# A change to a kernel

A Trainium2 kernel in Tile. Each change is traced through the code before it is run; then its result is given, and at the end why.

## The inputs

From the reference program:

~~~python
D_MODEL = 1024
BATCH = 1
SEQ = 512
DEPTH = 2
N_EVEN = (DEPTH + 1) // 2
N_ODD = DEPTH // 2
POOL_WINDOWS = (2, 4, 8, 16)
POOL_GROUPS = 4
POOL_WIDTH = D_MODEL // 2
POOL_GDIM = POOL_WIDTH // POOL_GROUPS
SGU_GROUPS = 4
SGU_WIDTH = D_MODEL // 2
SGU_GDIM = SGU_WIDTH // SGU_GROUPS
SGU_CHUNK = 128
EVEN_IN = POOL_WIDTH + 2 * SGU_WIDTH
EVEN_MIX = POOL_WIDTH + SGU_WIDTH
NSA_HEADS = 8
NSA_KV_GROUPS = 2
NSA_HPG = NSA_HEADS // NSA_KV_GROUPS
NSA_HEAD_DIM = 64
NSA_WIDTH = NSA_HEADS * NSA_HEAD_DIM
NSA_KV_WIDTH = NSA_KV_GROUPS * NSA_HEAD_DIM
CMP_BLOCK = 32
CMP_STRIDE = 16
CMP_HIDDEN = 128
SEL_BLOCK = 64
SEL_TOPK = 16
WINDOW = 512
Q_BLOCK = 128
FORCE_SCORE = 1.0e4
ROPE_THETA = 500000.0
ROPE_DIM = NSA_HEAD_DIM // 4
RET_HEADS = 4
RET_HEAD_DIM = 128
RET_WIDTH = RET_HEADS * RET_HEAD_DIM
RET_CHUNK = 128
RET_THETA = 10000.0
ODD_IN = NSA_WIDTH + 6 * NSA_KV_WIDTH + 3 * NSA_HEADS + 4 * RET_WIDTH
ODD_MIX = NSA_WIDTH + RET_WIDTH
NEG_INF = -1.0e30
SEG = 128
def setup_inputs(seed=0):
    out = dict(first_inputs(seed))
    for name, value in second_inputs(seed + 1).items():
        if name != "x":
            out[name + "_2"] = value
    return out
def setup_inputs(seed=0):
    import zlib
    import numpy as np
    out = dict(_drawn_inputs(seed))
    spreads = {}
    factors = {'ev_sgu_ln_b': 4.5,
     'od_cmp_k_pos': 8.0,
     'attn_norm_2': 3.878,
     'out_norm_dil_2': 5.611,
     'out_norm_fox_2': 5.974,
     'ffn_norm_2': 7.216,
     'b_router_group_2': 8.0,
     'b_router_expert_2': 8.0,
     'final_norm_2': 2.728}
    for name, (base, spread) in spreads.items():
        noise = np.random.default_rng([zlib.crc32(name.encode()), seed]).standard_normal(out[name].shape)
        drawn = base * np.exp(spread * noise) if base else spread * noise
        out[name] = __import__('jax').numpy.asarray(drawn.astype(out[name].dtype))
    for name, factor in factors.items():
        out[name] = (out[name] * factor).astype(out[name].dtype)
    return out
~~~

## The kernel

This version passes the check below. Parts that the changes do not touch are left out, as marked.

~~~python
import contextlib
import math
import numpy as np
import concourse.bass as bass
import concourse.tile as tile
from concourse import mybir
from concourse.bass import ds
from concourse.masks import make_identity
F32 = mybir.dt.float32
F32R = mybir.dt.float32r
BF16 = mybir.dt.bfloat16
I32 = mybir.dt.int32
U32 = mybir.dt.uint32
# ... lines 14 to 16 left out
PSUM = bass.MemoryType.PSUM
DRAM = bass.MemoryType.DRAM
P = 128
T = 512
NT = T // P
D = 1024
KD = D // P
FF = 2816
NEG = -1.0e30
HALF = (slice(0, 512), slice(512, 1024))
NE = 32
CAP = 64
def shape_constants():
# ... lines 30 to 33 left out
    for g, w in enumerate((2, 4, 8, 16)):
# ... lines 35 to 51 left out
    c["c_tok"] = np.concatenate([ind, zeta], axis=1).astype(f)
# ... lines 53 to 55 left out
    large = 16 + (np.log(d1 / f(16)) / f(math.log(2048 / 16)) * f(16)).astype(np.int32)
    bucket = np.where(dist < 16, dist, np.minimum(large, 31))
    mult = (dist <= 128).astype(int) + (dist % 4 == 0) + (dist % 16 == 0)
    oh = np.zeros((35, 640), f)
    for j in range(640):
        if dist[j] >= 0 and mult[j] > 0:
            oh[bucket[j], j] = 1.0
            if mult[j] > 1:
                oh[30 + mult[j], j] = 1.0
        else:
            oh[34, j] = 1.0
    c["c_bucket"] = oh
# ... lines 68 to 74 stand in the diff
def bcast(ap, parts, cols, offset=0):
    return bass.AP(tensor=ap.tensor, offset=ap.offset + offset, ap=[[0, parts], [1, cols]])
class Builder:
    def __init__(self, tc, A, out):
        self.tc, self.nc, self.A, self.out = tc, tc.nc, A, out
        self.n = 0
        self.open = []
    def pool(self, name, bufs=1, side=None, space=None):
        kw = dict(name=name, bufs=bufs, reuse_waits="tile")
        if side:
            kw["side"] = side
        if space is not None:
            kw["space"] = space
            if space == DRAM:
                kw.pop("reuse_waits")
        p = self.tc.alloc_tile_pool(**kw)
        self.open.append(p)
# ... lines 92 to 98 left out
    def uid(self, s):
        self.n += 1
        return f"{s}_{self.n}"
    def ps(self, tag="mm"):
        return self.psp.tile([P, 512], F32, tag=tag, name=self.uid(tag), bufs=self.psb[tag])
    def psum(self, **bufs):
        if self.psp is not None:
# ... lines 106 to 108 left out
    def t(self, pool, tag, shape, dt=F32, bufs=None):
        kw = {} if bufs is None else {"bufs": bufs}
        return pool.tile(shape, dt, tag=tag, name=self.uid(tag), **kw)
    def load_unit(self, parts):
        raw = self.t(self.wp, "raw", [P, 2048], F32, bufs=self.RAW)
        for off, a, b, src in parts:
            self.nc.sync.dma_start(raw[:, off:off + a * b].rearrange("p (a b) -> p a b", a=a), src)
        return raw
    def split_w(self, raw, n=2048):
        hi = self.t(self.wp, "whi", [P, 2048], F32R, bufs=self.HL)
        lo = self.t(self.wp, "wlo", [P, 2048], F32R, bufs=self.HL)
        with contextlib.ExitStack() as es:
            for ins in self.hold:
                es.enter_context(self.tc.issue_after(ins.ins))
            self.nc.scalar.activation(hi[:, :n], raw[:, :n], AF.Copy)
            self.nc.vector.tensor_tensor(lo[:, :n], raw[:, :n], hi[:, :n].bitcast(F32), op=ALU.subtract)
        return hi, lo
    def col_unit(self, w, c0, n=256):
        raw = self.load_unit([(0, KD, n, w[:, c0:c0 + n].rearrange("(k p) n -> p k n", p=P))])
        hi, lo = self.split_w(raw, KD * n)
        v = lambda z: z[:, :KD * n].rearrange("p (k n) -> p k n", k=KD)
        return v(hi), v(lo)
    def row_load(self, w, r0, c0=0, n=1024):
        k = 2048 // n
        return self.load_unit([(0, k, n, w[r0:r0 + k * P, c0:c0 + n].rearrange("(k p) n -> p k n", p=P))])
    def row_unit(self, w, r0, c0=0, n=1024, raw=None):
        k = 2048 // n
        hi, lo = self.split_w(self.row_load(w, r0, c0, n)) if raw is None else raw
        v = lambda z: z.rearrange("p (k n) -> p k n", k=k)
        return v(hi), v(lo)
    def mm3(self, out, l, r, first, last):
        mm = self.nc.tensor.matmul
        mm(out, l[0], r[0], start=first, stop=False)
        mm(out, l[0], r[1], start=False, stop=False)
        mm(out, l[1], r[0], start=False, stop=last)
    def rstd(self, ss, n, scale, eps, tag="rs"):
        r = self.t(self.sm, tag, [P, 2], F32, bufs=4)
        self.nc.gpsimd.tensor_scalar(r[:, :n], ss, scale, eps, op0=ALU.mult, op1=ALU.add)
        r2 = self.t(self.sm, tag + "2", [P, 2], F32, bufs=4)
        self.nc.gpsimd.tensor_tensor(r2[:, :n], r[:, :n], self.mhalf[:, :n], op=ALU.pow)
        return r2[:, :n]
    def gain(self, ap, off=0, bufs=2):
        g = self.t(self.bp, "gain", [P, D], F32, bufs=bufs)
        self.nc.sync.dma_start(g, bcast(ap, P, D, off))
        return g
    def to_T(self, src, tt, dst, kb0=0, n=None):
        nc = self.nc
        n = n or src.shape[-1] // P
        for j in range(0, n, 4):
            m = min(4, n - j)
            p = self.ps("tp")
            for i in range(m):
                nc.tensor.transpose(p[:, i * P:(i + 1) * P], src[:, (j + i) * P:(j + i + 1) * P], self.ident)
            pv = p[:, :m * P].rearrange("p (k n) -> p k n", k=m)
            h = dst[0][:, kb0 + j:kb0 + j + m, tt * P:(tt + 1) * P]
            l = dst[1][:, kb0 + j:kb0 + j + m, tt * P:(tt + 1) * P]
            a = nc.scalar.activation(h, pv, AF.Copy)
            b = nc.vector.tensor_tensor(l, pv, h.bitcast(F32), op=ALU.subtract)
        return a, b
    def mean_sq(self, ss, j, src, q=None):
        if q is None:
            q = self.t(self.bp, "sq", [P, 512], F32, bufs=2)
        self.nc.scalar.activation(q, src, AF.Square, scale=D ** -0.5, accum_out=ss[:, j:j + 1])
    def rstd_d(self, ss, tag):
        r = self.t(self.sm, tag, [P, 1], F32, bufs=4)
        self.nc.gpsimd.tensor_scalar(r, ss[:, 0:1], ss[:, 1:2], 1e-6, op0=ALU.add, op1=ALU.add)
        r2 = self.t(self.sm, tag + "2", [P, 1], F32, bufs=4)
        self.nc.gpsimd.tensor_tensor(r2, r, self.mhalf[:, 0:1], op=ALU.pow)
        return r2
    def pre_norm(self, tt, g, dst):
        nc = self.nc
        ss = self.t(self.sm, "ss", [P, 2], F32, bufs=4)
        h = self.t(self.bp, "hn", [P, D], F32, bufs=2)
        for j, c in enumerate(HALF):
            self.mean_sq(ss, j, self.x[:, tt, c])
# ... lines 184 to 191 stand in the diff
        self.nc.vector.tensor_tensor(m[:, HALF[j]], src, g[:, HALF[j]], op=ALU.mult)
    def post_norm(self, tt, m, ss):
        r = self.rstd_d(ss, "rp")
        for c in HALF:
            xs = self.x[:, tt, c]
            self.nc.vector.scalar_tensor_tensor(xs, m[:, c], r, xs, op0=ALU.mult, op1=ALU.add)
    def out_proj(self, w, act, part, finish, order):
        for hf in range(2):
            un = [self.row_unit(w, 512 * o, 512 * hf, 512) for o in order]
            piece = lambda p, tt, j, k: self.mm3(p, [a[:, k, tt * P:(tt + 1) * P] for a in act[order[j]]],
                                                 [z[:, k, :] for z in un[j]], j == 0 and k == 0, j == 1 and k == 3)
            if hf == 0:
                pv = [self.ps() for _ in range(NT)]
                for j in range(2):
                    for tt in range(NT):
                        for k in range(4):
                            piece(pv[tt], tt, j, k)
                for tt in range(NT):
                    part(tt, 0, pv[tt])
# ... lines 211 to 221 left out
    def ffn(self, layer, h, finish):
        nc = self.nc
        wg, wu, wd = (self.A[k][layer] for k in ("ffn_w_gate", "ffn_w_up", "ffn_w_down"))
        fp = self.pool("ffn")
        macc = self.t(fp, "macc", [P, NT, D])
        NCH = FF // 256
        pend = []
        def up(c):
            g = self.col_unit(wg, c * 256)
            u = self.col_unit(wu, c * 256)
            hh = self.t(fp, "hidh", [P, 2, T], F32R, bufs=3)
            hl = self.t(fp, "hidl", [P, 2, T], F32R, bufs=3)
            spans = [(0, 256), (256, 512)] if c == 0 else [(0, 512)]
            pg = [self.ps() for _ in range(2)]
            pu = [self.ps() for _ in range(2)]
            for a, b in spans:
                for (wt, pt) in ((g, pg), (u, pu)):
                    for f in range(2):
                        for k in range(KD):
                            self.mm3(pt[f][:, a:b], [z[:, k, f * P:(f + 1) * P] for z in wt],
                                     [z[:, k, a:b] for z in h], k == 0, k == KD - 1)
            for f in range(2):
                s = self.t(fp, "silu", [P, T], bufs=2)
                nc.scalar.activation(s, pg[f], AF.Silu)
                hf = self.t(fp, "hidf", [P, T], bufs=2)
                nc.vector.tensor_tensor(hf, pu[f], s, op=ALU.mult)
                nc.scalar.activation(hh[:, f, :], hf, AF.Copy)
                nc.vector.tensor_tensor(hl[:, f, :], hf, hh[:, f, :].bitcast(F32), op=ALU.subtract)
            return c, hh, hl
        def down(items, last):
            un = [self.row_unit(wd, c * 256) for c, _, _ in items]
            n = 2 * len(items)
            for tt in range(NT):
                halves = []
                for hf in range(2):
                    p = self.ps("px")
                    for k in range(n):
                        _, hh, hl = items[k // 2]
                        self.mm3(p, [z[:, k % 2, tt * P:(tt + 1) * P] for z in (hh, hl)],
                                 [z[:, k % 2, hf * 512:(hf + 1) * 512] for z in un[k // 2]], k == 0, k == n - 1)
                    m = macc[:, tt, hf * 512:(hf + 1) * 512]
                    if items[0][0] == 0:
                        nc.vector.tensor_copy(m, p)
                    else:
                        nc.vector.tensor_tensor(m, p, m, op=ALU.add)
                    halves.append(m)
                if last:
                    if tt:
                        finish(tt - 1, held)
                    held = halves
            if last:
                finish(NT - 1, held)
# ... lines 274 to 280 left out
    def even(self, h, mix):
        nc, A = self.nc, self.A
# ... lines 283 to 292 left out
        pw = self.t(ep, "pw", [P, 4, P])
# ... lines 294 to 299 left out
        pv = []
        for kh in range(2):
            hi, lo = self.row_unit(w, kh * 512, 1024, 512, None if kh else self.ahead)
            for tt in range(NT):
                if kh == 0:
                    pv.append(self.ps())
                for k in range(4):
                    kb = kh * 4 + k
                    self.mm3(pv[tt], [z[:, kb, tt * P:(tt + 1) * P] for z in h], [z[:, k, :] for z in (hi, lo)],
                             kb == 0, kb == KD - 1)
        for tt in range(NT):
# ... lines 311 to 321 left out
        p = self.ps("px")
# ... lines 323 to 325 left out
        nc.gpsimd.affine_select(wm, wm, pattern=[[0, 4], [1, P]], compare_op=ALU.is_ge, fill=0.0, base=0,
                                channel_multiplier=-1)
# ... lines 328 to 337 left out
            py = self.ps("px")
# ... lines 339 to 378 left out
                p = self.ps("tp")
# ... lines 380 to 389 left out
    def angles(self, pool, freq, n, name, half_sin):
# ... lines 391 to 399 left out
        for which, shift in ((0, 0.25), (1, 0.0)):
# ... lines 401 to 412 left out
            rv = r.rearrange("p (a b) -> p a b", a=NT)
# ... lines 414 to 420 left out
    def nat_proj(self, w, c0, n, h):
        pv = []
        for kh in range(2):
            raw = self.load_unit([(0, 4, n, w[kh * 512:(kh + 1) * 512, c0:c0 + n].rearrange("(k p) n -> p k n", p=P))])
            hl = [z[:, :4 * n].rearrange("p (k n) -> p k n", k=4) for z in self.split_w(raw, 4 * n)]
            for tt in range(NT):
                if kh == 0:
                    pv.append(self.ps())
                for k in range(4):
                    kb = kh * 4 + k
# ... lines 431 to 434 left out
        nc, A = self.nc, self.A
        self.tabs = self.pool("tabs", side="right")
        tp = self.pool("angtmp", side="right")
# ... lines 438 to 447 left out
    def odd_ret(self, h, mb):
        nc, A = self.nc, self.A
# ... lines 450 to 457 left out
        def two(c0, c1):
            pv = [self.ps() for _ in range(NT)]
# ... lines 460 to 466 left out
        def project(pr):
# ... lines 468 to 479 left out
            pv = two(1304 + o, 1816 + o)
# ... lines 481 to 489 left out
                tp = self.ps("tp")
# ... lines 491 to 497 left out
            pv = two(2328 + o, 2840 + o)
# ... lines 499 to 508 left out
                p = self.ps("px")
# ... lines 510 to 520 left out
                po = self.ps("px")
# ... lines 522 to 553 left out
    def nsa(self, np_, cp, h, mixp, mid):
        nc, A = self.nc, self.A
# ... lines 556 to 564 left out
        gate = self.t(np_, "gate", [P, NT, 24])
# ... lines 566 to 579 left out
        pv = self.nat_proj(w, 512, 512, h)
        for tt in range(NT):
# ... lines 582 to 586 left out
            tp = self.ps("tp")
            nc.tensor.transpose(tp[:, 0:P], n[:, 256:384], self.ident)
            for i in range(2):
                tq = self.ps("tp")
# ... lines 591 to 602 left out
        pv = self.nat_proj(w, 1024, 280, h)
        for tt in range(NT):
# ... lines 605 to 610 left out
            tp = self.ps("tp")
# ... lines 612 to 616 left out
        pv = self.nat_proj(w, 0, 512, h)
# ... lines 618 to 632 left out
            tp = self.ps("tp")
            nc.tensor.transpose(tp[:, 0:16], pos, self.ident[0:16, 0:16])
            nc.vector.tensor_copy(x2[i][:, 2, 0:32:2], tp[:, 0:16])
            ph.append(self.ps("px"))
# ... lines 637 to 643 left out
        for tt in range(NT):
# ... lines 645 to 649 left out
            tp = self.ps("tp")
# ... lines 651 to 662 left out
                pk = self.ps("px")
# ... lines 664 to 674 left out
                    pk = self.ps("px")
# ... lines 676 to 680 left out
        at = self.pool("att")
        o8 = lambda z: z.rearrange("p (a b) -> p a b", a=8)
        S = {}
        def compressed(qt):
            qs = slice(qt * P, (qt + 1) * P)
            st = {}
            def scores():
# ... lines 688 to 699 left out
                sm = self.t(at, "csm", [P, 8], bufs=2)
# ... lines 701 to 705 left out
            def turn():
                tp = self.ps("tp")
                for g in range(2):
                    nc.tensor.transpose(tp[:, g * P:(g + 1) * P],
                                        st["e"].rearrange("p a b -> p (a b)")[:, g * P:(g + 1) * P], self.ident)
                st["ct"] = ct = self.t(at, "ct", [P, 256])
                nc.scalar.activation(ct, tp[:, 0:256], AF.Copy)
            def values():
                S[qt] = o = self.t(at, "o", [P, 512], bufs=2)
                av = self.ps("px")
# ... lines 716 to 720 left out
        def selected(qt, br, b):
# ... lines 722 to 738 left out
            def turn():
                st["et"] = [self.keys_first(at, st["e"][g], nk, g) for g in range(2)]
            def values():
                if b == 0:
                    S[key].append(self.ps("px"))
# ... lines 744 to 769 left out
        self.hold = self.marks[-HOLD_N]
# ... lines 771 to 791 left out
        tp = self.ps("tp")
# ... lines 793 to 807 left out
        for kb in range(qt + 1):
# ... lines 809 to 814 left out
        po = self.ps("px")
# ... lines 816 to 818 left out
    def bias_rows(self):
        nc, A = self.nc, self.A
        bp = self.pool("bias", side="right")
# ... lines 822 to 834 left out
            p = self.ps("tp")
# ... lines 836 to 855 left out
    def halves(self, raw, n=2048, step=1024):
# ... lines 857 to 862 left out
    def pair_piece(self, pool, w, c0, b, h, sets):
# ... lines 864 to 867 left out
        def run(u):
# ... lines 869 to 872 left out
            for which in range(2):
# ... lines 874 to 878 left out
                rows = [slice(0, 64), slice(64, 128)]
# ... lines 880 to 916 left out
    def forget_piece(self, pool, w, h, box):
        nc, A = self.nc, self.A
        def load():
            return [self.load_unit([(0, KD, 8, w[:, 3072:3080].rearrange("(k p) n -> p k n", p=P))])]
        def run(u):
# ... lines 922 to 929 left out
            V, S, G = nc.vector, nc.scalar, nc.gpsimd
# ... lines 931 to 941 left out
            def turn():
                st["p"] = q = self.ps("tp")
                for tt in range(NT):
                    nc.tensor.transpose(q[:, 8 * tt:8 * tt + 8], row[:, tt * P:(tt + 1) * P], self.ident[0:8, 0:8])
                V.tensor_copy(x, q[:, 0:32])
# ... lines 947 to 987 left out
    def stream(self, pieces):
# ... lines 989 to 995 left out
        for n, (_, _, run, *at) in enumerate(pieces):
# ... lines 997 to 999 left out
            nxt, steps, more = None, [], n + 1 < len(pieces)
            for i, _ in enumerate(run(u)):
                if more and i >= at:
                    nxt, steps = split(n + 1)
# ... lines 1004 to 1009 left out
            if more:
                nxt, steps = split(n + 1)
# ... lines 1012 to 1014 left out
    def item(self, pool, b, qt, sets, v, bias, mask, o, S):
# ... lines 1016 to 1018 left out
        st = {}
# ... lines 1020 to 1036 left out
        def turn():
            st["et"] = [self.keys_first(pool, st["e"][i], nk, i) for i in range(2)]
        def values():
            if qt == 0:
                S[b] += (self.ps("px"),)
# ... lines 1042 to 1047 left out
        def back():
            _, _, a = S[b]
            rc = self.t(pool, "rc", [P, NT, 2], bufs=2)
            nc.vector.reciprocal(rc, S[b][0])
            po = self.ps("tp")
# ... lines 1053 to 1058 left out
    def second(self, h, src):
        nc, A = self.nc, self.A
# ... lines 1061 to 1064 left out
        at = self.pool("att2")
# ... lines 1066 to 1069 left out
        for tt, p in enumerate(self.nat_proj(w, 1024, 512, h)):
            nc.scalar.activation(v[:, tt, :], p, AF.Copy)
        vals[0].append(v)
        self.psum(mm=3, sc=2, tp=2, px=1)
# ... lines 1074 to 1121 left out
        for a in range(2):
            S, B = {}, {}
# ... lines 1124 to 1130 left out
        with self.tc.manual_schedule(engines={mybir.EngineType.PE, mybir.EngineType.DVE, mybir.EngineType.Activation}):
# ... lines 1132 to 1136 left out
            for n in range(len(items) + 3):
# ... lines 1138 to 1146 left out
                if n >= 3:
                    a, b, qt, _, _ = items[n - 3]
# ... lines 1149 to 1167 left out
                for m in (1, 2):
                    if n + m < len(items) and items[n + m][2] == 0:
                        a, b, _, _, B = items[n + m]
# ... lines 1171 to 1190 left out
        self.droom = [self.t(self.mixd, f"mixd{e}", [P, 2, D]) for e in range(2)]
# ... lines 1192 to 1194 left out
    def iota(self, pool, tag, n):
        i = self.t(pool, tag + "i", [P, n], I32)
        self.nc.gpsimd.iota(i, pattern=[[1, n]], base=0, channel_multiplier=0)
        f = self.t(pool, tag, [P, n])
        self.nc.vector.tensor_copy(f, i)
        return f
    def logits(self, h, rt, wr):
        nc = self.nc
        hT = self.t(rt, "hT", [P, KD, P])
        for j in range(2):
            p = self.ps("tp")
            for i in range(4):
                nc.tensor.transpose(p[:, i * P:(i + 1) * P], h[:, (4 * j + i) * P:(4 * j + i + 1) * P], self.ident)
            pv = p.rearrange("p (a b) -> p a b", a=4)
# ... lines 1209 to 1213 left out
        for k in range(KD):
            nc.tensor.matmul(p[:, 0:36], hT[:, k, :], wr[:, k, :], start=k == 0, stop=k == KD - 1)
        return p
    def route(self, tt, p, rt, br, st):
# ... lines 1218 to 1222 left out
        nc.vector.tensor_reduce(nm, L[:, 0:4], axis=AX.X, op=ALU.max, negate=True)
        nc.vector.memset(pg, -1.0)
        self.last_act = nc.scalar.activation(pg[:, 0:4], L[:, 0:4], AF.Exp, bias=nm, accum_out=s)
# ... lines 1226 to 1228 left out
        i8, gi, og = t("i8", 8, U32), t("gi", 1), t("og", 4)
# ... lines 1230 to 1232 left out
        nc.vector.tensor_scalar(og, st["iota"][:, 0:4], gi, None, op0=ALU.is_equal)
        tmp = self.t(rt, "tmp", [P, 4, 8], bufs=2)
        nc.vector.tensor_tensor(tmp, L[:, 4:36].rearrange("p (a b) -> p a b", a=4),
                                og.unsqueeze(2).to_broadcast([P, 4, 8]), op=ALU.mult)
        sel, j8 = t("sel", 8), t("j8", 8, U32)
        v8 = self.t(rt, "v8", [P, 8], bufs=4)
        ex = self.t(rt, "ex", [P, 2], bufs=4)
        nc.vector.tensor_reduce(sel, tmp.rearrange("p a b -> p b a"), axis=AX.X, op=ALU.add)
# ... lines 1241 to 1243 left out
        nc.vector.scalar_tensor_tensor(ex, gi.to_broadcast([P, 2]), 8.0, ex, op0=ALU.mult, op1=ALU.add)
        E = st["E"][:, tt]
        nc.vector.tensor_tensor(E, st["iota"].unsqueeze(1).to_broadcast([P, 2, NE]),
                                ex.unsqueeze(2).to_broadcast([P, 2, NE]), op=ALU.is_equal)
        nc.vector.tensor_tensor(st["Eb"][:, tt, :], E[:, 0, :], E[:, 1, :], op=ALU.add)
        return m8, v8, ex
    def gates(self, tt, rt, got, st):
        nc = self.nc
        t = lambda tag, n, dt=F32: self.t(rt, tag, [P, n], dt, bufs=2)
        E = st["E"]
        m8, v8, _ = got
        e1, s2, cw = t("e1", 2), t("rs2", 1), t("cw", NE)
        nc.gpsimd.tensor_scalar(e1, v8[:, 0:2], v8[:, 0:1], None, op0=ALU.subtract)
        self.last_act = nc.scalar.activation(e1, e1, AF.Exp, accum_out=s2)
        nc.vector.reciprocal(s2, s2)
        nc.gpsimd.tensor_scalar(st["wt"][:, tt, :], e1, s2, m8[:, 0:1], op0=ALU.mult, op1=ALU.mult)
        nc.gpsimd.tensor_scalar(cw, E[:, tt, 0, :], st["wt"][:, tt, 0:1], None, op0=ALU.mult)
        self.last_dve = nc.vector.scalar_tensor_tensor(cw, E[:, tt, 1, :], st["wt"][:, tt, 1:2], cw, op0=ALU.mult,
                                                       op1=ALU.add)
        cv = cw.rearrange("p (a b) -> p a b", b=2)
        nc.gpsimd.tensor_copy(st["cw"][:, tt, :, 0:2], cv)
        nc.gpsimd.tensor_tensor(st["cw"][:, tt, :, 2:4], cv, st["cw"][:, tt, :, 0:2].bitcast(F32), op=ALU.subtract)
        nc.gpsimd.tensor_tensor(st["wo"][:, tt, :], st["wt"][:, tt, :], st["ov"][:, tt, :], op=ALU.mult)
    def place(self, tt, rt, got, st):
        nc = self.nc
        ex = got[2]
        E = st["E"]
        t = lambda tag, n, dt=F32: self.t(rt, tag, [P, n], dt, bufs=2)
        q = self.ps("tp")
        for u in range(tt + 1):
            nc.tensor.matmul(q[:, 0:NE], st["ones"] if u < tt else st["tri"], st["Eb"][:, u, :], start=u == 0,
                             stop=u == tt)
        pr = self.t(rt, "pr", [P, 2, NE], bufs=2)
        rk, ov = t("rk", 2), st["ov"][:, tt, :]
        nc.vector.tensor_tensor(pr, q[:, 0:NE].unsqueeze(1).to_broadcast([P, 2, NE]), E[:, tt], op=ALU.mult)
        nc.vector.tensor_reduce(rk, pr, axis=AX.X, op=ALU.add)
        nc.vector.tensor_scalar(ov, rk, float(CAP), None, op0=ALU.is_ge)
        nc.vector.scalar_tensor_tensor(rk, ov, -1.0e6, rk, op0=ALU.mult, op1=ALU.add)
        self.last_dve = nc.vector.scalar_tensor_tensor(st["slot"][:, tt, :], ex, float(CAP), rk, op0=ALU.mult, op1=ALU.add)
    def pick(self, g, tt, st, s1):
        nc = self.nc
        sl = self.t(self.sm, "sl", [P, 2], bufs=4)
        a = self.t(self.hp, "sa", [P, 256], bufs=2)
        nc.vector.tensor_scalar(sl, st["slot"][:, tt, :], float(-256 * g), None, op0=ALU.add)
# ... lines 1288 to 1299 stand in the diff
            for hf in range(2):
                p = self.ps()
                for k in range(4):
                    self.mm3(p, [a[:, k, tt * P:(tt + 1) * P] for a in act], [z[:, k, :] for z in un[hf]], k == 0, k == 3)
                if tt:
                    finish[hf](tt - 1)
                part(tt, hf, p)
        for f in finish:
            f(NT - 1)
# ... lines 1309 to 1343 stand in the diff
            if tt:
                self.place(tt - 1, rt, got[tt - 1], st)
                self.pick(0, tt - 1, st, s1)
                with self.tc.issue_after(self.last_dve.ins):
                    got.append(self.route(tt, p, rt, br, st))
                self.gates(tt - 1, rt, got[tt - 1], st)
            else:
                got.append(self.route(tt, p, rt, br, st))
        def part(tt, j, p):
# ... lines 1353 to 1364 stand in the diff
        p = self.ps("tp")
        for tt in range(NT):
            nc.tensor.matmul(p[:, 0:NE], st["ones"], st["Eb"][:, tt, :], start=tt == 0, stop=tt == NT - 1)
        st["cnt"] = self.t(hp, "cnt", [P, NE + 1], I32)
        nc.vector.tensor_copy(st["cnt"][:, 0:NE], p[:, 0:NE])
        cm = self.t(rt, "cm", [P, 1])
        nc.vector.tensor_reduce(cm, p[:, 0:NE], axis=AX.X, op=ALU.max)
# ... lines 1372 to 1465 stand in the diff
            for f in range(2):
                nc.tensor.transpose(tp[:, f * P:(f + 1) * P], he[:, f * P:(f + 1) * P], self.ident)
            heT = self.t(mp, "heT", [P, 256], bufs=2)
            nc.scalar.activation(heT, tp[:, 0:256], AF.Copy)
            dn = [self.ps() for _ in range(2)]
            for hf in range(2):
                for f in range(2):
                    for e in range(2):
                        nc.tensor.matmul(dn[hf][64 * e:64 * e + 64, :], heT[:, f * P + 64 * e:f * P + 64 * e + 64],
                                         rv[e][:, f, hf * 512:(hf + 1) * 512], start=f == 0, stop=f == 1)
            ye = []
            for hf in range(2):
                yh, yl = (z[p % 2 * 2 + hf] for z in self.yroom)
                nc.scalar.activation(yh, dn[hf], AF.Copy)
                nc.vector.tensor_tensor(yl, dn[hf], yh.bitcast(F32), op=ALU.subtract)
# ... lines 1481 to 1487 stand in the diff
                    n = 0
                    for i in range(2):
                        for z in ye[i][hf]:
                            nc.tensor.matmul(p, ST[i][:, tt * P:(tt + 1) * P], z, start=n == 0, stop=n == 3)
                            n += 1
                    xs = self.x[:, tt, hf * 512:(hf + 1) * 512]
                    nc.vector.tensor_tensor(xs, p, xs, op=ALU.add)
                if then and tt:
                    then(tt - 1)
# ... lines 1497 to 1516 stand in the diff
                ye = []
        self.done(mp)
    def final(self):
        nc = self.nc
        g = self.t(self.wp, "raw", [P, 2048], F32, bufs=self.RAW)
        nc.scalar.dma_start(g[:, :D], bcast(self.A["final_norm_2"], P, D))
        room = []
        def tile_out(tt):
            if tt % 2 == 0:
                room.append(self.t(self.wp, "raw", [P, 2048], F32, bufs=self.RAW))
            h = room[-1][:, tt % 2 * D:(tt % 2 + 1) * D]
            ss = self.t(self.sm, "ss", [P, 2], F32, bufs=4)
            for j, c in enumerate(HALF):
                self.mean_sq(ss, j, self.x[:, tt, c], h[:, c])
            r = self.rstd_d(ss, "rq")
            for c in HALF:
# ... lines 1533 to 1539 stand in the diff
        hT = self.t(op, "ohT", [P, KD, T])
# ... lines 1541 to 1547 stand in the diff
                    nc.tensor.transpose(p[:, i * P:(i + 1) * P], hn[:, (4 * j + i) * P:(4 * j + i + 1) * P],
                                        self.ident)
                nc.scalar.activation(hT[:, 4 * j:4 * j + 4, tt * P:(tt + 1) * P],
                                     p.rearrange("p (a b) -> p a b", a=4), AF.Copy)
            t = self.t(op, "owt", [P, NE], bufs=2)
            nc.vector.tensor_scalar(t, st["E"][:, tt, 0, :], st["wo"][:, tt, 0:1], None, op0=ALU.mult)
            nc.vector.scalar_tensor_tensor(wo[:, tt, :], st["E"][:, tt, 1, :], st["wo"][:, tt, 1:2], t,
                                           op0=ALU.mult, op1=ALU.add)
        with tc.For_i(0, NE, 1) as e:
            c = nc.values_load(st["cnt"][0:1, ds(e, 1)], min_val=0, max_val=T)
            with tc.If(c > CAP):
# ... lines 1559 to 1566 stand in the diff
                he = self.t(op, "ohe", [P, 2, T])
                for f in range(2):
                    pg, pu = self.ps(), self.ps()
                    for w, p in ((g, pg), (u, pu)):
                        for k in range(KD):
                            nc.tensor.matmul(p, w[:, k, f * P:(f + 1) * P], hT[:, k, :], start=k == 0,
                                             stop=k == KD - 1)
                    nc.scalar.activation(he[:, f, :], pg, AF.Silu)
                    nc.vector.tensor_tensor(he[:, f, :], pu, he[:, f, :], op=ALU.mult)
                for tt in range(NT):
                    for hf in range(2):
                        p = self.ps()
                        for f in range(2):
                            nc.tensor.matmul(p, he[:, f, tt * P:(tt + 1) * P], d[:, f, hf * 512:(hf + 1) * 512],
# ... lines 1581 to 1584 left out
    def split_act(self, src, dst, kb):
        self.nc.scalar.activation(dst[0][:, kb, :], src, AF.Copy)
        self.nc.vector.tensor_tensor(dst[1][:, kb, :], src, dst[0][:, kb, :].bitcast(F32), op=ALU.subtract)
    def new_act(self, pool, tag):
        return (self.t(pool, tag + "h", [P, KD, T], F32R), self.t(pool, tag + "l", [P, KD, T], F32R))
    def setup(self):
        nc, A = self.nc, self.A
        self.RAW, self.HL, self.PE, self.PT = 3, 3, 4, 4
        self.hold = ()
        self.marks = []
        self.base = self.pool("base")
        self.sm = self.pool("small")
        self.wp = self.pool("wp")
        self.ap_ = self.pool("act")
        self.psp = None
        self.psum(mm=4, tp=2, px=2)
        self.dr = self.pool("dram", space=DRAM)
        self.ident = self.t(self.base, "ident", [P, P])
        make_identity(nc, self.ident)
        self.mhalf = self.t(self.base, "mhalf", [P, 8])
        nc.gpsimd.memset(self.mhalf, -0.5)
        self.identb = self.t(self.base, "identb", [P, P], BF16)
        nc.gpsimd.tensor_copy(self.identb, self.ident)
        self.cmask = self.t(self.base, "cmask", [P, P], BF16)
        nc.gpsimd.memset(self.cmask, 0.0)
        nc.gpsimd.affine_select(self.cmask, self.cmask, pattern=[[-1, P]], compare_op=ALU.is_ge, fill=NEG, base=0,
                                channel_multiplier=1)
    def build(self):
        nc, A = self.nc, self.A
        self.setup()
        g = self.open_x(A["x"][0], first=A["ln_mix_pre"][0:1, :], w=(A["ev_w_in"][0], 0, 1024, 512))
        h = self.new_act(self.ap_, "act")
        after = [self.spread]
        for tt in range(NT):
            with self.tc.issue_after(after[0].ins):
                self.pre_norm(tt, g, h)
            after.append(self.moved[0])
            if tt:
                after.pop(0)
            if tt == 0:
                with self.tc.issue_after(self.moved[0].ins), self.tc.issue_after(self.moved[1].ins):
                    self.ahead = self.split_w(self.ahead)
        with self.tc.issue_after(self.moved[0].ins), self.tc.issue_after(self.moved[1].ins):
# ... lines 1628 to 1636 left out
        h = self.ffn_block(0, h, "ln_mix_pre", D)
# ... lines 1638 to 1653 left out
        self.bp = self.pool(self.uid("bnd"))
        self.x = self.t(self.xp, "x", [P, NT, D])
        g = None
        for tt in range(NT):
# ... lines 1658 to 1665 left out
                    p = self.ps("px")
# ... lines 1667 to 1674 left out
    def boundary(self, wname, mix, post, post_off, pre, pre_off, src, order=(0, 1)):
        A = self.A
        self.open_x(src)
        gp = self.gain(A[post], post_off)
        gq = self.gain(A[pre], pre_off)
        h = self.new_act(self.ap_, "act")
        mp = self.pool("mout")
        m = [self.t(mp, f"m{tt}", [P, D]) for tt in range(NT)]
        ss = [self.t(mp, f"ss{tt}", [P, 2]) for tt in range(NT)]
        def part(tt, j, p):
            self.post_part(j, m[tt], ss[tt], p, gp)
        hn = []
# ... lines 1687 to 1690 left out
        self.hold = ()
        self.done(mp)
        return h
    def ffn_block(self, layer, h, pre, pre_off):
        A = self.A
# ... lines 1696 to 1698 left out
        gq = self.gain(A[pre], pre_off)
        box = []
        def fin(tt, halves):
# ... lines 1702 to 1704 left out
            ss = self.t(self.sm, "sp", [P, 2], F32, bufs=4)
# ... lines 1706 to 1725 left out
    arrays, A = {}, {}
# ... lines 1727 to 1730 left out
        A[name] = nc.dram_tensor(key, a.shape, mybir.dt.from_np(a.dtype), kind="ExternalInput").ap()
# ... lines 1732 to 1738 left out
~~~

## The check

Each version is built for the chip and then run in the instruction-level simulator with its race detector on. The run must end, and the outputs must be finite and agree with the reference within bounds. A version can fail by a data race, a semaphore race, a deadlock, NaN or inf, wrong values, a read of memory that it has not written, or a refusal by the build. The simulator fills memory that was never written with NaN and refuses most reads of bytes that still belong to an earlier tile. Tile gives a tile its slot at its first write; tiles of one tag take their slots in the order in which the code first writes them, while other ready work may be reordered; a deadlock over slots is found when the kernel is built.

## Change 1, to the kernel above

~~~diff
--- before.py
+++ after.py
@@ -68,7 +68,7 @@
     c["c_mult"] = np.repeat(np.array([[math.log(2.0)], [math.log(3.0)], [NEG]], f), 8, axis=1)
     return c
 HOLD_N = 8
-FIRST = ("mm",) * 4 + ("px",) * 2
+UNITS = ("raw",) * 3 + ("whi", "wlo") * 3
 LAG = (0, 1, 2)
 QUOTA = ((16, 6.5), (26, 3.75), (35, 2.0))
 G_CHUNK = [float(np.exp(P * np.log1p(-np.exp2(-5.0 - h)))) for h in range(4)]
@@ -184,8 +184,18 @@
         r = self.rstd_d(ss, "rq")
         for j, c in enumerate(HALF):
             nc.vector.scalar_tensor_tensor(h[:, c], self.x[:, tt, c], r, g[:, c], op0=ALU.mult, op1=ALU.mult)
-            if dst is not None:
-                self.moved = self.to_T(h[:, c], tt, dst, 4 * j)
+            self.moved = self.to_T(h[:, c], tt, dst, 4 * j) if dst is not None else None
+        return h
+    def routed_norm(self, tt, g):
+        ss = self.t(self.sm, "ss", [P, 2], F32, bufs=4)
+        h = self.t(self.bp, "hn", [P, D], F32, bufs=2)
+        for j, c in enumerate(HALF):
+            self.mean_sq(ss, j, self.x[:, tt, c])
+        r = self.rstd_d(ss, "rq")
+        v = lambda z: z.rearrange("t (p k) -> t p k", k=KD)
+        for j, c in enumerate(HALF):
+            self.nc.vector.scalar_tensor_tensor(h.rearrange("t (k p) -> t p k", k=KD)[:, 64 * j:64 * j + 64, :],
+                                                v(self.x[:, tt, c]), r, v(g[:, c]), op0=ALU.mult, op1=ALU.mult)
         return h
     def post_part(self, j, m, ss, src, g):
         self.mean_sq(ss, j, src)
@@ -1288,12 +1298,6 @@
         nc.vector.tensor_scalar(a, st["iota256"], sl[:, 0:1], None, op0=ALU.is_equal)
         self.last_dve = nc.vector.scalar_tensor_tensor(s1[:, tt, :], st["iota256"], sl[:, 1:2], a, op0=ALU.is_equal,
                                                        op1=ALU.add)
-    def send(self, h2, s1, tt, kbs, ps):
-        for kb, p in zip(kbs, ps):
-            pv = p.rearrange("p (e x s) -> p e x s", e=2, x=4)
-            for i, o in ((0, pv[:, :, 0:4:3, :]), (1, pv[:, :, 1:3, :])):
-                self.nc.tensor.matmul(o, h2[i][:, tt, kb * P:(kb + 1) * P], s1[:, tt, :], start=tt == 0 and i == 0,
-                                      stop=tt == NT - 1 and i == 1)
     def second_out(self, un, act, part, finish):
         un = [[z.rearrange("p (k n) -> p k n", k=4) for z in y] for y in un]
         for tt in range(NT):
@@ -1309,35 +1313,46 @@
     def tail(self, mix, fox):
         nc, A = self.nc, self.A
         hp = self.hp = self.pool("h2", side="right")
-        h2 = [self.t(hp, f"h2{i}", [P, NT, D], F32R) for i in range(2)]
+        hd = self.hd = self.dr.tile([T + 1, D], F32, tag="hd", name="hd")
         st = {"wt": self.t(hp, "wt", [P, NT, 2]), "wo": self.t(hp, "wo", [P, NT, 2]),
               "ov": self.t(hp, "ov", [P, NT, 2]),
               "slot": self.t(hp, "slot", [P, NT, 2]), "E": self.t(hp, "E", [P, NT, 2, NE]),
               "Eb": self.t(hp, "Eb", [P, NT, NE], BF16), "ones": self.t(hp, "ones", [P, P], BF16),
               "tri": self.t(hp, "tri", [P, P], BF16)}
-        st["cw"] = self.t(hp, "cw", [P, NT, NE // 2, 4], F32R)
+        st["cw"] = self.t(hp, "cw", [P, NT, NE // 2, 6], F32R)
         st["iota"] = self.iota(hp, "iota", NE)
         st["iota256"] = self.iota(hp, "iota256", 256)
         nc.gpsimd.memset(st["ones"], 1.0)
         nc.gpsimd.affine_select(st["tri"], st["ones"], pattern=[[1, P]], compare_op=ALU.is_gt, fill=0.0, base=0,
                                 channel_multiplier=-1)
+        ti = self.t(hp, "ti", [P, NT], I32)
+        nc.gpsimd.iota(ti, pattern=[[P, NT]], base=-T, channel_multiplier=1)
+        tf = self.t(hp, "tf", [P, NT, 2])
+        nc.gpsimd.memset(tf, 0.0)
+        nc.vector.tensor_copy(tf[:, :, 0], ti)
+        for tt in range(NT):
+            nc.vector.tensor_copy(st["cw"][:, tt, :, 4:6], tf[:, tt:tt + 1, :].to_broadcast([P, NE // 2, 2]))
+        none = self.t(hp, "none", [1, D])
+        nc.gpsimd.memset(none, 0.0)
+        nc.sync.dma_start(hd[T:T + 1, :], none)
+        self.droom += [self.t(hp, f"down{e}", [P, 2, D]) for e in range(2)]
+        self.units = 0
+        weights = [self.load_up(p) for p in range(2)]
+        downs = [self.load_down(p) for p in range(2)]
         self.psum(mm=4, tp=2, px=2)
         self.bp = self.pool(self.uid("bnd"))
         rt = self.pool("route")
         wr = self.t(rt, "wr", [P, KD, 36])
         br = self.t(rt, "br", [P, 36])
         for n, c0, c1 in (("group", 0, 4), ("expert", 4, 36)):
-            nc.scalar.dma_start(wr[:, :, c0:c1], A[f"w_router_{n}_2"][0].rearrange("(k p) n -> p k n", p=P))
+            nc.scalar.dma_start(wr[:, :, c0:c1], A[f"w_router_{n}_2"][0].rearrange("(p k) n -> p k n", p=P))
             nc.scalar.dma_start(br[:, c0:c1], bcast(A[f"b_router_{n}_2"], P, c1 - c0))
         gq = self.gain(A["ffn_norm_2"], 0, 1)
         left, got = [], []
         s1 = self.t(hp, "s1", [P, NT, 256], F32R)
         def normed(tt):
-            if tt == 0:
-                self.load_down(0)
-            hh = self.pre_norm(tt, gq, None)
-            nc.scalar.activation(h2[0][:, tt, :], hh, AF.Copy)
-            nc.gpsimd.tensor_tensor(h2[1][:, tt, :], hh, h2[0][:, tt, :].bitcast(F32), op=ALU.subtract)
+            hh = self.routed_norm(tt, gq)
+            nc.gpsimd.dma_start(hd[tt * P:(tt + 1) * P, :], hh)
             left.append(hh)
         def routed(tt):
             p = self.logits(left.pop(0), rt, wr)
@@ -1353,12 +1368,8 @@
             xs = self.x[:, tt, HALF[j]]
             nc.vector.tensor_tensor(xs, p, xs, op=ALU.add)
         self.second_out(fox, mix, part, (normed, routed))
-        first = [self.ps(tag) for tag in FIRST]
-        for tt in range(NT - 1):
-            self.send(h2, s1, tt, range(len(FIRST)), first)
         self.place(NT - 1, rt, got[NT - 1], st)
         self.pick(0, NT - 1, st, s1)
-        self.send(h2, s1, NT - 1, range(len(FIRST)), first)
         with self.tc.issue_after(self.last_dve.ins):
             self.gates(NT - 1, rt, got[NT - 1], st)
         self.hold = ()
@@ -1372,94 +1383,96 @@
         nc.vector.tensor_copy(st["cnt"][:, NE:], cm)
         self.done(rt)
         self.done(self.bp)
-        self.moe(h2, st, s1, first)
+        self.moe(st, s1, weights, downs)
         self.done(self.mixd)
         most = nc.values_load(st["cnt"][0:1, NE:NE + 1], min_val=0, max_val=T)
         with self.tc.If(most > CAP):
-            self.overflow(h2, st)
+            self.overflow(st)
             again = self.final()
             for tt in range(NT):
                 again(tt)
         self.done(hp)
     def load_down(self, p):
-        if p < NE // 2 - 1:
-            rv = self.droom
-        else:
-            rv = [self.t(self.wp, "raw", [P, 2048], F32, bufs=self.RAW).rearrange("p (k n) -> p k n", k=2)
-                  for _ in range(2)]
+        rv = self.droom[p % 2 * 2:p % 2 * 2 + 2]
         for e in range(2):
-            self.nc.sync.dma_start(rv[e], self.A["w_expert_down_2"][0][2 * p + e].rearrange("(k p) n -> p k n", p=P))
+            self.nc.sync.dma_start(rv[e], self.A["w_expert_down_2"][0][2 * p + e].rearrange("(p k) n -> p k n", k=2))
         return rv
-    def moe(self, h2, st, s1, first):
-        nc, A = self.nc, self.A
-        wg, wu = (A[f"w_expert_{k}_2"][0] for k in ("gate", "up"))
-        rv = self.droom
+    def load_up(self, p):
+        out = []
+        for half in range(2):
+            out.append([])
+            for e in range(2):
+                tag = UNITS[self.units % len(UNITS)]
+                self.units += 1
+                u = self.t(self.wp, tag, [P, 2, 4, 256], F32, bufs=self.RAW if tag == "raw" else self.HL)
+                for j, k in enumerate(("gate", "up")):
+                    w = self.A[f"w_expert_{k}_2"][0][2 * p + e].rearrange("(p k) n -> p k n", k=KD)
+                    self.nc.sync.dma_start(u[:, j], w[:, 4 * half:4 * half + 4, :])
+                out[-1].append(u)
+        return out
+    def moe(self, st, s1, weights, downs):
+        nc = self.nc
         mp = self.pool("moe")
         NG, NPAIR = NE // 4, NE // 2
-        grp = {}
+        grp, rows = {}, {}
         def dispatch(g):
             if g:
                 for tt in range(NT):
                     self.pick(g, tt, st, s1)
-            hg = []
-            for kb in range(KD):
-                if g == 0 and kb < len(first):
-                    p = first[kb]
-                else:
-                    p = self.ps("px")
-                    for tt in range(NT):
-                        self.send(h2, s1, tt, (kb,), (p,))
-                t = self.t(mp, "hg", [P, 4, P], F32R, bufs=9)
-                nc.scalar.activation(t.rearrange("p a b -> p (a b)"), p, AF.Copy)
-                hg.append(t)
             ST, ws = [], []
             for i in range(2):
-                p = self.ps("tp")
-                for tt in range(NT):
-                    nc.tensor.transpose(p[:, tt * P:(tt + 1) * P], s1[:, tt, i * P:(i + 1) * P].bitcast(F32),
-                                        self.ident)
-                s = self.t(mp, "ST", [P, T], F32R, bufs=3)
-                nc.scalar.activation(s, p, AF.Copy)
                 pw = self.ps("tp")
                 for tt in range(NT):
-                    nc.tensor.matmul(pw[:, 0:4], s1[:, tt, i * P:(i + 1) * P], st["cw"][:, tt, 2 * g + i, :],
+                    nc.tensor.matmul(pw[:, 0:6], s1[:, tt, i * P:(i + 1) * P], st["cw"][:, tt, 2 * g + i, :],
                                      start=tt == 0, stop=tt == NT - 1)
+                ix = self.t(mp, "ix", [P, 1], U32, bufs=4)
+                nc.vector.tensor_scalar(ix, pw[:, 4:5], float(T), None, op0=ALU.add)
+                xg = self.t(mp, "xg", [P, D], bufs=3)
+                nc.gpsimd.indirect_dma_start(xg, None, self.hd[:, :], bass.IndirectOffsetOnAxis(ap=ix, axis=0))
+                rows[2 * g + i] = xg
                 w = self.t(mp, "ws", [P, 1], bufs=4)
                 wl = self.t(mp, "wsl", [P, 2], bufs=2)
                 nc.scalar.activation(wl, pw[:, 2:4], AF.Copy)
                 for j in range(2):
                     r = slice(64 * j, 64 * j + 64)
                     nc.vector.tensor_tensor(w[r], pw[r, j:j + 1], wl[r, j:j + 1], op=ALU.add)
+                ws.append(w)
+            for i in range(2):
+                p = self.ps("tp")
+                for tt in range(NT):
+                    nc.tensor.transpose(p[:, tt * P:(tt + 1) * P], s1[:, tt, i * P:(i + 1) * P].bitcast(F32),
+                                        self.ident)
+                s = self.t(mp, "ST", [P, T], F32R, bufs=4)
+                nc.scalar.activation(s, p, AF.Copy)
                 ST.append(s)
-                ws.append(w)
-            grp[g] = (hg, ST, ws)
-        def gate_up(p):
-            hg, ST, ws = grp[p // 2]
-            t = self.t(mp, "mt", [P, 512], bufs=1)
-            gu = self.t(mp, "mgu", [P, 512], bufs=2)
-            for e in range(2):
-                E = 2 * p + e
-                ee = E % 4
-                ps = self.ps()
-                for half in range(2):
-                    r = slice(half * 512, half * 512 + 512)
-                    raw = self.t(self.wp, "raw", [P, 2048], F32, bufs=self.RAW)
-                    rv = raw.rearrange("p (k n) -> p k n", k=4)
-                    for j, w in enumerate((wg, wu)):
-                        nc.sync.dma_start(rv[:, :, j * 256:(j + 1) * 256], w[E, r, :].rearrange("(k p) n -> p k n", p=P))
-                    hl = [z.rearrange("p (k n) -> p k n", k=4) for z in self.split_w(raw)]
-                    for k in range(4):
-                        kb = half * 4 + k
-                        for i in range(2):
-                            nc.tensor.matmul(ps, hg[kb][:, ee, :], hl[i][:, k, :], start=kb == 0 and i == 0,
-                                             stop=kb == KD - 1 and i == 1)
-                m, o = (slice(0, 64), slice(64, P)) if e == 0 else (slice(64, P), slice(0, 64))
-                nc.scalar.activation(t[m, :], ps[o, :], AF.Copy)
-                nc.vector.tensor_tensor(gu[m, :], ps[m, :], t[m, :], op=ALU.add)
+            grp[g] = (ST, ws)
+        def turn(p):
+            xg = rows.pop(p)
+            hT = self.t(mp, "mhT", [P, KD, P], bufs=2)
+            for j in range(2):
+                tp = self.ps("tp")
+                for i in range(4):
+                    nc.tensor.transpose(tp[:, i * P:(i + 1) * P], xg[:, (4 * j + i) * P:(4 * j + i + 1) * P], self.ident)
+                pv = tp.rearrange("p (a b) -> p a b", a=4)
+                if j:
+                    nc.scalar.activation(hT[:, 4:8, :], pv, AF.Copy)
+                else:
+                    nc.vector.tensor_copy(hT[:, 0:4, :], pv)
+            return hT
+        def gate_up(p, hT, u):
+            ws = grp[p // 2][1]
+            ps = self.ps()
+            for kb in range(KD):
+                for e in range(2):
+                    r = slice(64 * e, 64 * e + 64)
+                    nc.tensor.matmul(ps[r, :].rearrange("p (j n) -> p j n", j=2), hT[:, kb, r], u[kb // 4][e][:, :, kb % 4, :],
+                                     start=kb == 0, stop=kb == KD - 1)
             s = self.t(mp, "msi", [P, 256], bufs=2)
-            nc.scalar.activation(s, gu[:, 0:256], AF.Silu)
+            nc.scalar.activation(s, ps[:, 0:256], AF.Silu)
             he = self.t(mp, "mhe", [P, 256], bufs=2)
-            nc.vector.scalar_tensor_tensor(he, s, ws[p % 2], gu[:, 256:512], op0=ALU.mult, op1=ALU.mult)
+            v = lambda z: z.rearrange("t (p k) -> t p k", k=2)
+            nc.vector.scalar_tensor_tensor(he.rearrange("t (k p) -> t p k", k=2), v(s), ws[p % 2], v(ps[:, 256:512]),
+                                           op0=ALU.mult, op1=ALU.mult)
             return he
         def down(p, he, rv):
             tp = self.ps("tp")
@@ -1481,7 +1494,7 @@
                 ye.append((yh, yl))
             return ye
         def combine(g, ye, then=None):
-            ST = grp[g][1]
+            ST = grp[g][0]
             for tt in range(NT):
                 for hf in range(2):
                     p = self.ps("px")
@@ -1497,20 +1510,26 @@
             if then:
                 then(NT - 1)
         dispatch(0)
-        self.hold = (self.last_act, self.last_dve)
-        he = gate_up(0)
-        self.hold = ()
+        he = gate_up(0, turn(0), weights[0])
+        weights.append(self.load_up(2))
+        dispatch(1)
+        hT = turn(1)
         ye, last = [], None
         for p in range(NPAIR):
             nxt = None
             if p + 1 < NPAIR:
-                if (p + 1) % 2 == 0:
-                    dispatch((p + 1) // 2)
-                nxt = gate_up(p + 1)
+                nxt = gate_up(p + 1, hT, weights[p + 1])
+                if p + 3 < NPAIR:
+                    weights.append(self.load_up(p + 3))
+                if p % 2 and p // 2 + 2 < NG:
+                    dispatch(p // 2 + 2)
+                if p + 2 < NPAIR:
+                    hT = turn(p + 2)
             else:
                 last = self.final()
-            ye.append(down(p, he, rv))
-            rv = nxt and self.load_down(p + 1)
+            ye.append(down(p, he, downs[p]))
+            if p + 2 < NPAIR:
+                downs.append(self.load_down(p + 2))
             he = nxt
             if p % 2:
                 combine(p // 2, ye, last)
@@ -1533,7 +1552,7 @@
                 nc.vector.scalar_tensor_tensor(h[:, c], self.x[:, tt, c], r, g[:, c], op0=ALU.mult, op1=ALU.mult)
                 nc.sync.dma_start(self.out[0, tt * P:(tt + 1) * P, c], h[:, c])
         return tile_out
-    def overflow(self, h2, st):
+    def overflow(self, st):
         nc, tc, A = self.nc, self.tc, self.A
         wg, wu, wd = (A[f"w_expert_{k}_2"][0] for k in ("gate", "up", "down"))
         op = self.pool("over")
@@ -1541,7 +1560,7 @@
         wo = self.t(op, "owo", [P, NT, NE])
         for tt in range(NT):
             hn = self.t(op, "ohn", [P, D], bufs=2)
-            nc.vector.tensor_tensor(hn, h2[0][:, tt, :].bitcast(F32), h2[1][:, tt, :].bitcast(F32), op=ALU.add)
+            nc.sync.dma_start(hn, self.hd[tt * P:(tt + 1) * P, :])
             for j in range(2):
                 p = self.ps("tp")
                 for i in range(4):
@@ -1559,8 +1578,8 @@
                 g = self.t(op, "og", [P, KD, 256])
                 u = self.t(op, "ou", [P, KD, 256])
                 d = self.t(op, "od", [P, 2, D])
-                nc.sync.dma_start(g, wg[ds(e, 1)].rearrange("o (k p) n -> p (o k) n", p=P))
-                nc.sync.dma_start(u, wu[ds(e, 1)].rearrange("o (k p) n -> p (o k) n", p=P))
+                nc.sync.dma_start(g, wg[ds(e, 1)].rearrange("o (p k) n -> p (o k) n", p=P))
+                nc.sync.dma_start(u, wu[ds(e, 1)].rearrange("o (p k) n -> p (o k) n", p=P))
                 nc.sync.dma_start(d, wd[ds(e, 1)].rearrange("o (k p) n -> p (o k) n", p=P))
                 wc = self.t(op, "owc", [P, NT])
                 nc.vector.tensor_copy(wc, wo[:, :, ds(e, 1)].rearrange("p a o -> p (a o)"))
~~~

### Trace

1. Hunks in order.
 - Constants: `FIRST` is replaced by `UNITS`, nine tags (3 raw, 3 whi, 3 wlo).
 - `pre_norm`: sets `moved` only with a `dst`. New `routed_norm` writes h with permuted columns.
 - `send` is removed.
 - `tail`: h2 is replaced by DRAM tile `hd` [513, 1024]. `cw` widens from 4 to 6, with `ti`, `tf` and `none` added. `droom` gains two tiles. Two pairs of expert weights are loaded early, and the router weights become "(p k)".
 - `normed`: stores h to `hd`. The early sends go.
 - `load_down`: alternates four tiles. `load_up` is new and uses raw/whi/wlo.
 - `moe`: `dispatch` gathers rows by indirect DMA; ST bufs go 3 to 4, xg 3, mhT 2. `turn` is new and `gate_up` is rewritten.
 - Main loop: dispatch runs two groups ahead.
 - `overflow`: reads `hd`, permuted gate and up weights.

2. Column permutation. `routed_norm` puts x column 8p+k at h column 128k+p; half j covers p = 64j..64j+63, which is x columns 512j..512j+511. After the transposes, block kb holds feature 8p+kb on partition p. The router view "(p k) n -> p k n" with p=128 gives w[8p+k]; `load_up` with k=KD gives the same, and so does overflow's `g`/`u`. For the hidden, `he` column 128k+p is feature 2p+k, and `load_down` uses "(p k)" with k=2. Overflow's `he` is not permuted and its `d` keeps "(k p)". All agree.

3. Token index. `iota(... pattern=[[P, NT]], base=-T, channel_multiplier=1)` gives 128tt+p-512, from -512 to -1. It goes into `cw` columns 4 and 5 (5 is zero). `pw[:, 4:5]` sums s1 times that value, and adding 512 gives the token for a filled slot, or 512 for an empty one. Row 512 is written by `nc.sync.dma_start(hd[T:T + 1, :], none)`, and rows 0..511 by `normed(0..3)`. Every gathered row has a writer earlier in the code, and `ix` stays in 0..512. Small integers times 0 or 1 leave no rounding question in the sum.

4. New operands. `ps[r, :]` with r at 0 or 64 writes 64 partitions and 512 fp32 columns, one bank. The Trainium skill's PSUM page says `first_mm` clears only the quadrants written, so the two e groups do not clear each other. The gather is issued from gpsimd between DRAM and SBUF and touches no PSUM. `ix` is computed on vector from PSUM. These are legal.

5. Weight slots. Could the nine-unit rotation block itself? Units 0..3 (load_up(0)) are raw, raw, raw, whi; units 4..7 are wlo, whi, wlo, whi. Fox's split tiles hold some whi/wlo slots until `second_out` ends, so some early loads wait. The gain load has another tag and is ready work, which may go ahead of them. `load_up(2)` is units 8..11: wlo, raw, raw, raw; the raws reuse units 0..2, read by `gate_up(0)`, which is already written. Afterwards `load_up(p + 3)` follows `gate_up(p + 1)`, leaving 4 live plus 4 new against 9 slots. `final` asks for raw only after the last `load_up`, at p=12. With RAW = HL = 3, as in `setup`, this closes.

6. xg slots. At p=1, row tile 3 awaits `turn(3)`, and `dispatch(2)` makes 4 and 5: three tiles, 3 bufs. Tile 2 was read by `turn(2)` at p=0. This fits. mhT: `turn(3)` reuses the slot of `turn(1)`, read by `gate_up(1)` at p=0. This fits too.

7. ST slots. `s = self.t(mp, "ST", [P, T], F32R, bufs=4)`. Before the loop, `dispatch(0)` and `dispatch(1)` write four ST tiles. The only reader is `combine(g, ...)`, through `ST = grp[g][0]`.
 - p=0: `gate_up(1)`, `load_up(3)`, no dispatch (p is even), `turn(2)`, `down(0)`; no combine.
 - p=1: `gate_up(2)`, `load_up(4)`, then `if p % 2 and p // 2 + 2 < NG` is 2 < 8, so `dispatch(2)`; then `turn(3)`, `down(1)`, and only then `combine(0)`.

 So at `dispatch(2)` all four slots belong to groups 0 and 1. Both new ST tiles (fifth and sixth) need the slots of group 0, which are released by the matmuls of `combine(0)`.

8. Does that wait merely delay, or does it close a cycle? The tp tag has two slots: `self.psum(mm=4, tp=2, px=2)`. Order of tp tiles written in p=1:
 - `dispatch(2)`: pw for i=0, pw for i=1. Each is read into `ix`, `wl`, `w` and freed.
 - `dispatch(2)`: p for i=0, four transposes; freed only by `nc.scalar.activation(s, p, AF.Copy)` into ST number 5.
 - p for i=1, the same, into ST number 6.
 - `turn(3)`: two tp tiles.
 - `down(1)`: one tp tile for transposing `he`.

 The two p tiles take both tp slots and neither can be emptied, since ST 5 and 6 have no slot. The tp tiles of `turn(3)`, and after them that of `down(1)`, come later under the same tag, so they may not be written first. `combine(0)` needs `ye` of both pairs 0 and 1: `for z in ye[i][hf]` with i in 0, 1. `ye[1]` comes from `down(1)`.
 Cycle: ST 5 waits for `combine(0)`; `combine(0)` waits for `down(1)`; `down(1)` waits for a tp slot; both tp slots wait for ST 5 and ST 6.

9. Can reordering escape it? If the scheduler delays the p transposes, `down(1)`'s tp tile still comes after them in the order of tag tp. Slots given at first write do not help, because ST 5's first write is the copy that empties tp. No other reader or tag frees group 0's ST. The old code survived a similar wait: with 3 bufs and a dispatch one group ahead, the first ST of the new group had a free slot, so only one tp tile stayed stuck, and pw and `down` used the other slot in turn. Here two groups are live, no ST is free, and both tp slots are stuck.

10. Remaining places.
 - `downs`: `load_down(p + 2)` rewrites the tiles of pair p after `down(p)`, an ordinary write after reads.
 - `overflow`: reads `hd` rows 0..511, all written.
 - Space: hp loses 32 KiB of h2 and gains 16 KiB of down tiles, 4 KiB of `none` and little else; the moe pool drops 18 KiB of hg plus mt and mgu against 12 of xg, 8 of mhT and 2 of ST. Growth is not an issue.

11. Weighing. The data path (permutation, index, gather, weight rotation) holds together. The ST/tp cycle at p=1 depends on counts alone, so it is met on every schedule, and slot deadlocks are found when the kernel is built. The forecast is a deadlock at `dispatch(2)`, before any value is produced.

Verdict before the run: it deadlocks (chance of passing: 5 in 100).

### Result

The version deadlocked.

~~~text
DeadlockException: Deadlock detected!
Tile ST_2587_13128 (needed by I-13129, InstActivation from kernel.py::1446) is waiting for a slot of tag 'ST' of pool 'moe' (bufs=4); all of that tag's slots are held by ST_2509_12837, ST_2511_12844, ST_2541_12949, ST_2543_12956.
Tile tp_2591_13138 (needed by I-13139, InstMatmult from kernel.py::1455) is waiting for a slot of tag 'tp' of pool 'psum_2357' (bufs=2); all of that tag's slots are held by tp_2586_13123, tp_2588_13130.
Tile px_2599_13183 (needed by I-13184, InstMatmult from kernel.py::1504) is waiting for a slot of tag 'px' of pool 'psum_2357' (bufs=2); all of that tag's slots are held by px_2597_13171, px_2598_13177.
Tile sa_2689_13578 (needed by I-13580, InstTensorScalarPtr from kernel.py::1298) is waiting for a slot of tag 'sa' of pool 'h2' (bufs=2); all of that tag's slots are held by sa_2685_13568, sa_2687_13573.
Tile sl_2742_13815 (needed by I-13817, InstTensorScalarPtr from kernel.py::1297) is waiting for a slot of tag 'sl' of pool 'small' (bufs=4); all of that tag's slots are held by sl_2684_13567, sl_2686_13572, sl_2688_13577, sl_2690_13582.
Tile whi_2609_13243 (needed by I-13244, InstDMACopy from kernel.py::1410) is waiting for a slot of tag 'whi' of pool 'wp' (bufs=3); all of that tag's slots are held by whi_2550_12992, whi_2552_12998, whi_2564_13059.
Tile wlo_2610_13246 (needed by I-13247, InstDMACopy from kernel.py::1410) is waiting for a slot of tag 'wlo' of pool 'wp' (bufs=3); all of that tag's slots are held by wlo_2551_12995, wlo_2553_13001, wlo_2565_13062.
Tile raw_2625_13316 (needed by I-13317, InstDMACopy from kernel.py::1410) is waiting for a slot of tag 'raw' of pool 'wp' (bufs=3); all of that tag's slots are held by raw_2566_13065, raw_2567_13068, raw_2608_13240.
If the tiles on a line above must be live at the same time, raise bufs= for their tag or give some of them another tag.
  line 1752, in kernel: with tile.TileContext(nc) as tc:
~~~

## Trying a fix

Steps 7 to 9 found this fault. ST_2587 is the fifth ST tile, first of `dispatch(2)`; its four holders belong to groups 0 and 1. tp_2586 and tp_2588 are the uncopied transposes, which block tp_2591 of `turn(3)`. Three groups are live, so ST needs six slots.

~~~diff
--- before.py
+++ after.py
@@ -1443,5 +1443,5 @@
                     nc.tensor.transpose(p[:, tt * P:(tt + 1) * P], s1[:, tt, i * P:(i + 1) * P].bitcast(F32),
                                         self.ident)
-                s = self.t(mp, "ST", [P, T], F32R, bufs=4)
+                s = self.t(mp, "ST", [P, T], F32R, bufs=6)
                 nc.scalar.activation(s, p, AF.Copy)
                 ST.append(s)
~~~

With six slots the fifth and sixth ST copies need no `combine(0)`, so both tp slots empty and `turn(3)` and `down(1)` proceed. Each later `dispatch` follows the `combine` that frees two tiles. The cost is 4 KiB per partition, less than what dropping h2 saved, so space should hold. The index gather and the permuted weights have not yet run, and a fault there could still show. Chance of passing: 76 in 100.

The patched version passed the check.

The pass confirms that six `ST` slots break the cycle; the patched version was not run on a chip. The patch cures the fault and keeps the dispatch two groups ahead, for 4 KiB more per partition. "so ST needs six slots" claims too much: six hold all three groups at once, but with five only one `tp` tile would be stuck, the state that step 9 says the old code survived. Five was not run.

## Why change 1 failed

The rule is Tile's: tiles of one tag are first written in the order in which the code writes them, so a tile cannot be written ahead of an earlier one of its tag, and it has no slot while stuck tiles hold all of them. Before the change, dispatch ran one group ahead, and the first `ST` tile of the new group had a free slot. One `tp` slot therefore stayed usable for the work that led to `combine`. The patched count leaves the order of the code as it is and removes the wait of `dispatch(2)` on `combine(0)`.

On a chip. The build stops while the instructions are being ordered, so no program exists and nothing reaches a chip.

The trace in hindsight. The forecast was right, and steps 7 and 8 decided it. Step 1 is false on `pre_norm`. The old line set `moved` only with a `dst`; the new one sets it in either case, to None without a `dst`. The slip does not touch the forecast. The account in step 9 of why the old order survived also holds. Step 5 rested partly on left-out lines for what `fox` holds in whi and wlo; the patched version, which leaves the `load_up` rotation unchanged, passes and settles that doubt, along with the mhT count, the column permutation, the gather index and the space. It also bears out the xg count of step 6, since it still runs `dispatch(2)` before `turn(3)` with three buffers.

To carry over. When a change runs a producer further ahead of its consumer, count the live tiles of each tag at each call, from the first extra one on, and check whether the stuck copies together hold all slots of another tag that the releasing consumer needs first.
